# A change to a kernel

A Trainium2 kernel in raw Bass for eight cores. Each change is traced through the code before it is run; then its result is given, and at the end why.

## The inputs

From the reference program:

~~~python
D_MODEL = 1024
BATCH = 1
SEQ = 128
DEPTH = 1
DEC_BATCH = 1
DEC_SEQ = 1024
PAST_LEN = 256
GRID_W = 64
CHUNK = 128
EPS = 1e-6
N_DIR = 2
SSD_D_INNER = 1024
SSD_HEADDIM = 64
SSD_HEADS = SSD_D_INNER // SSD_HEADDIM
SSD_GROUPS = 4
SSD_STATE = 64
SSD_CONV = 3
SSD_CONV_CH = SSD_D_INNER + 2 * SSD_GROUPS * SSD_STATE
ML_HEADS = 8
ML_DV = 128
ML_DK = 64
ML_V_WIDTH = ML_HEADS * ML_DV
ML_QK_WIDTH = ML_HEADS * ML_DK
D_FF = 2816
FFN_CONV = 3
IN_SPLITS = (SSD_D_INNER, SSD_CONV_CH, N_DIR * SSD_HEADS, ML_QK_WIDTH, ML_QK_WIDTH, ML_V_WIDTH,
             ML_V_WIDTH, N_DIR * ML_HEADS, N_DIR * ML_HEADS, 2 * D_MODEL)
IN_COLS = sum(IN_SPLITS)
kernel_name = 'hybrid_ssd_mlstm_diffusion_step'
~~~

The reference program's inputs, by name, type and shape, before any split over the cores:

~~~text
x_prompt: float32 [1, 128, 1024]
x_sample: float32 [1, 1024, 1024]
state_ssd: float32 [1, 1, 2, 16, 64, 64]
state_mlstm_C: float32 [1, 1, 2, 8, 128, 64]
state_mlstm_n: float32 [1, 1, 2, 8, 64]
state_mlstm_m: float32 [1, 1, 2, 8]
c: float32 [1, 1024]
c_ctx: float32 [1024]
w_ada: float32 [1, 1024, 6144]
b_ada: float32 [1, 6144]
norm_mix: float32 [1, 1024]
w_in: float32 [1, 1024, 7744]
ssd_conv_w: float32 [1, 3, 1536]
ssd_conv_b: float32 [1, 1536]
ssd_dt_bias: float32 [1, 2, 16]
ssd_a_log: float32 [1, 2, 16]
ssd_d: float32 [1, 16]
ssd_norm: float32 [1, 1024]
w_o_ssd: float32 [1, 1024, 1024]
ml_i_bias: float32 [1, 2, 8]
ml_f_bias: float32 [1, 2, 8]
ml_norm: float32 [1, 1024]
w_o_ml: float32 [1, 1024, 1024]
w_out: float32 [1, 1024, 1024]
norm_ffn: float32 [1, 1024]
w_up: float32 [1, 1024, 5632]
ffn_conv_w: float32 [1, 3, 3, 2816]
ffn_conv_b: float32 [1, 2816]
w_down: float32 [1, 2816, 1024]
final_norm: float32 [1024]
~~~

## The kernel

This version passes the check below. Parts that the changes do not touch are left out, as marked.

~~~python
from contextlib import ExitStack
import numpy as np
import concourse.bass as bass
from concourse import mybir
F32 = mybir.dt.float32
F32R = mybir.dt.float32r
BF16 = mybir.dt.bfloat16
ACT = mybir.ActivationFunctionType
ALU = mybir.AluOpType
AX = mybir.AxisListType
CORES = 8
P = 128
D = 1024
KD = D // P
CTX = 128
LAT = 1024
GRID_W = 64
# ... lines 18 to 20 left out
OWN_L = OWN_R * GRID_W
WIN = OWN_L + 2 * GRID_W
OUTER = LAT - WIN
OWN_C = CTX // CORES
SEL = OWN_C + 2
# ... lines 26 to 28 left out
ALL = T + SEL + EDGE
# ... lines 30 to 32 left out
M = SEL + WIN
# ... lines 34 to 38 left out
NB = 3
AB = ALL // NB
# ... lines 41 to 43 left out
GROUP = 32
MH, DV, DK = 8, 128, 64
# ... lines 46 to 49 left out
FT = FF // P
# ... lines 51 to 63 left out
for _n, _w in (("ident", P), ("le", P), ("gt", P), ("ge", P), ("lt", P), ("ones", P), ("row127", P),
               ("row0", P), ("sign", 1), ("fwd", 1), ("bwd", 1), ("eps", 1), ("half0", 1), ("half1", 1), ("i16", 16),
               ("s8", 2), ("selp", SEL), ("le_sel", SEL), ("ge_sel", SEL), ("lone", 1), ("s36", SEL), ("before", NO), ("after", NO), ("seg_l", SEGS), ("seg_r", SEGS)):
# ... lines 67 to 71 left out
TX, TK, TQ, TZ, TO, TG = 1, 13, 17, 21, 29, 37
TC = TX + 10
NT = 53
SCAN_COLS = ((0, 0, W1), (1, O0, OUTER // 2), (2, O0 + OUTER // 2, OUTER // 2))
# ... lines 76 to 83 left out
RING, OUT_RING, XC_RING, K_RING, V_RING, UP_RING = 4, 3, 3, 3, 3, 4
O_RING = RING
STORED = {"m": 16 * 2, "ssd": 16 * 3, "ml": 16 * 4, "y": 16 * (4 + KD)}
def build(nc, a, o):
    scr = {
# ... lines 89 to 92 left out
        "gate": nc.dram_tensor("scr_gate", [2, P, KD, M], F32).ap(),
        "v": nc.dram_tensor("scr_v", [NA, P, D], F32).ap(),
    }
    with ExitStack() as ctx:
# ... lines 97 to 100 left out
        k["con"] = ctx.enter_context(nc.sbuf_tensor("con", [P, NCON], F32))
# ... lines 102 to 106 left out
        raw = ctx.enter_context(nc.sbuf_tensor("raw", [P, RING, KD, P], F32))
        flat = branch[:, :, :, :].rearrange("p a b c -> p (a b c)")
        early = {"u": flat[:, 0:3 * ALL].rearrange("p (r t) -> p r t", r=3),
                 "out": flat[:, 0:OUT_RING * T].rearrange("p (r t) -> p r t", r=OUT_RING),
                 "stored": [nc.alloc_semaphore(f"stored{i}") for i in range(OUT_RING)],
                 "xc": raw[:, :, :, :].rearrange("p a b c -> p (a b c)")[:, 0:XC_RING * 10 * C].rearrange(
                     "p (r i t) -> p r i t", r=XC_RING, i=10),
                 "xc_in": [nc.alloc_semaphore(f"xc_in{i}") for i in range(XC_RING)]}
        OPEN.clear()
        with ExitStack() as proj:
            cond = proj.enter_context(nc.sbuf_tensor("cond", [P, KD, GROUP], F32))
# ... lines 118 to 124 stand in the diff
        clear_sems(nc)
        ahead = {"raw": raw,
                 "gate": ctx.enter_context(nc.sbuf_tensor("gate_ml", [P, KD, M], F32)),
                 "raw_in": open_sems(nc, *[f"o_raw{i}" for i in range(O_RING)])}
        ahead["gate_in"], = open_sems(nc, "o_gate_ml")
        with ExitStack() as scan:
# ... lines 131 to 142 left out
        place = ctx.enter_context(nc.sbuf_tensor("place", [P, NFC], F32))
        up = {n: ctx.enter_context(nc.sbuf_tensor(f"{n}_u", [P, UP_RING, KD, P], dt)) for n, dt in
              (("raw", F32), ("wh", F32R), ("wl", F32R))}
        up["raw_in"] = open_sems(nc, *[f"u_raw{i}" for i in range(UP_RING)])
# ... lines 147 to 153 left out
def const(k, name, rows=slice(0, P), n=None, i=0):
    n = n or (P if CC[name] < 8 * P else 1)
    return k["con"][rows, CC[name] + i:CC[name] + i + n]
class Chain:
    def __init__(self, eng, sem):
        self.eng, self.sem, self.n = eng, sem, 0
# ... lines 160 to 162 left out
    def sync(self):
        self.eng.wait_ge(self.sem, self.n)
# ... lines 165 to 169 left out
    sems = [nc.alloc_semaphore(n) for n in names]
    OPEN.extend(sems)
    return sems
def clear_sems(nc, first=0):
    nc.clear_and_free_semaphores(OPEN[first:])
    nc.all_engine_barrier()
# ... lines 176 to 181 stand in the diff
        for bank, t0, n in cols:
            ins = pe.matmul(acc[:, bank, 0:n], w, act[:, kt, t0:t0 + n],
                            start=(kt == 0 and s), stop=(last_k and e))
    return ins
def ada_unit(pe, acc, cond, w, n):
    for kk in range(2):
        kt = 2 * (n % 4) + kk
        rows = slice(GROUP * (kt % 4), GROUP * (kt % 4 + 1))
        ins = pe.matmul(acc[rows, :], cond[:, kt, :], w[:, 4 * kk:4 * kk + 4, :], start=(kt < 4), stop=(kt >= 4),
                        skip_group_check=True)
    return ins
def ada_sum(pe, k, pmod, line, b):
    for j in range(4):
        ins = pe.matmul(pmod[:, 4 * b + j, :], line[:, j * P:(j + 1) * P], const(k, "s8", n=2), start=True, stop=True)
    return ins
def norm_mix(nc, a, k, cond, uh, ul, raw, raw_in, first, u):
# ... lines 198 to 215 stand in the diff
            "mod_done", "cond_ready", "scl_ready", "xn_ready", "u_ready", "hi_done", "lo_s", "lo_v", "lo_p", "chain_nm")
        x_in = open_sems(nc, *[f"x_in{i}" for i in range(KD)])
        wa_in = open_sems(nc, *[f"wa_in{i}" for i in range(OWN_RING)])
        unit_done, line_ready, cond_zero, ones_ready = open_sems(
            nc, "unit_done", "line_ready", "cond_zero", "ones_ready")
        block = ctx.enter_context(nc.Block())
        UNITS = 16
        LINES = (0, 2, 1, 3)
        HALF = KD // 2
        def unit(j):
            return 4 * LINES[j // 4] + j % 4
        def low_u_done(eng, i):
            if i < HALF:
                eng.wait_ge(lo_s, i + 1)
            elif i % 2:
                eng.wait_ge(lo_p, (i - HALF) // 2 + 1)
            else:
                eng.wait_ge(lo_v, (i - HALF) // 2 + 1)
        def pmod_at(half, i):
            return pmod[:, half, 2 * i:2 * i + 2]
        PART = ((0, slice(0, S0 + SEL)), (1, slice(S0 + SEL, ALL)))
        def low_part(eng, i):
            eng.wait_ge(hi_done, i + 1)
            return eng.tensor_tensor(ul[:, i, :], u[:, i % 3, :], uh[:, i, :].bitcast(F32), ALU.subtract)
        @block.sync
        def _(sp):
            sp.dma_start(craw[:, :, :], a["cond"]).then_inc(cond_in, 16)
            for i in range(KD):
                sp.dma_start(x[:, i, :], a["xT"][:, i, :]).then_inc(x_in[i], 16)
            sp.dma_start(k["con"][:, :], a["consts"]).then_inc(con_in, 16)
            for j in range(UNITS):
                if j >= OWN_RING:
                    sp.wait_ge(unit_done, j - OWN_RING + 1)
# ... lines 249 to 260 stand in the diff
            act.wait_ge(cond_zero, 1)
            act.activation(cond[:, :, 0:2], craw[:, :, :], ACT.Silu).then_inc(cond_ready, 1)
            for i in range(KD):
                act.wait_ge(x_in[i], 16)
                if i >= 3:
                    act.wait_ge(*((ss_done, (i - 3) // 2 + 1) if (i - 3) % 2 else (sq_used, (i - 3) // 2 + 1)))
                act.activation(sq[:, i % 3, :], x[:, i, :], ACT.Square).then_inc(sq_ready, 1)
            act.wait_ge(ss_done, HALF)
            act.wait_ge(con_in, 16)
            act.activation(rstd[:, :].rearrange("p (b n) -> p b n", n=AB), ss, ACT.Ln, bias=const(k, "eps"), scale=1.0 / D).then_inc(log, 1)
            act.wait_ge(log, 1)
            act.activation(rstd[:, :], rstd[:, :], ACT.Exp, scale=-0.5).then_inc(rstd_ready, 1)
            def line_out(b):
# ... lines 274 to 280 stand in the diff
                scaled = i < HALF
                act.wait_ge(u_ready if scaled else xn_ready, i % HALF + 1)
                for s, t in PART:
# ... lines 284 to 301 stand in the diff
            for p in range(HALF):
                pe.wait_ge(sq_used, p + 1)
                for bank in range(NB):
                    m = pe.matmul(ss[:, bank, :], ones[:, :], sq[:, (2 * p + 1) % 3, bank * AB:(bank + 1) * AB],
# ... lines 306 to 338 stand in the diff
            dve.memset(cond[:, :, :], 0.0).then_inc(cond_zero, 1)
            dve.memset(ones[:, :], 1.0).then_inc(ones_ready, 1)
            for p in range(HALF):
                dve.wait_ge(sq_ready, 2 * p + 2)
                pair = sq[:, (2 * p + 1) % 3, :]
                dve.tensor_tensor(pair, pair, sq[:, 2 * p % 3, :], ALU.add).then_inc(sq_used, 1)
            def modulation(half):
                dve.wait_ge(mod_done, 2 * half + 2)
                dve.wait_ge(par_in, 16)
                i0 = HALF * half
                for n0 in (i0, KD + i0):
                    src = pmod[:, half, 2 * n0:2 * (n0 + HALF)].rearrange("p (i s) -> p i s", s=2)
                    link.put(dve.tensor_tensor(k["mod"][:, n0:n0 + HALF, :], src,
                                               spread(col(k, "b_ada", n0, HALF).unsqueeze(2), [P, HALF, 2]), ALU.add))
                link.sync()
                for s in range(2):
                    dve.scalar_tensor_tensor(out=scl[:, i0:i0 + HALF, s], in0=k["mod"][:, KD + i0:KD + i0 + HALF, s],
                                             scalar=1.0, in1=col(k, "norm_mix", i0, HALF), op0=ALU.add,
                                             op1=ALU.mult).then_inc(scl_ready, 1)
                dve.wait_ge(scl_ready, 2 * half + 2)
            def scaled(i):
                if i >= 3:
                    low_u_done(dve, i - 3)
                for s, t in PART:
                    m = dve.scalar_tensor_tensor(out=u[:, i % 3, t], in0=x[:, i, t], scalar=scl[:, i, s:s + 1],
                                                 in1=rstd[:, t], op0=ALU.mult, op1=ALU.mult)
                m.then_inc(u_ready, 1)
            def shifted_low(i):
                dve.wait_ge(hi_done, i + 1)
                for s, t in PART:
                    m = dve.scalar_tensor_tensor(out=ul[:, i, t], in0=u[:, i % 3, t], scalar=k["mod"][:, i, s:s + 1],
                                                 in1=uh[:, i, t].bitcast(F32), op0=ALU.add, op1=ALU.subtract)
                m.then_inc(lo_s, 1)
            def modulated(i):
                dve.wait_ge(xn_ready, i - HALF + 1)
                low_u_done(dve, i - 3)
                for s, t in PART:
                    m = dve.tensor_scalar(u[:, i % 3, t], x[:, i, t], scl[:, i, s:s + 1], k["mod"][:, i, s:s + 1],
                                          ALU.mult, ALU.add)
                m.then_inc(u_ready, 1)
# ... lines 379 to 399 stand in the diff
            pool.wait_ge(rstd_ready, 1)
            for i in range(HALF, KD):
                pool.tensor_tensor(x[:, i, :], x[:, i, :], rstd[:, :], ALU.mult).then_inc(xn_ready, 1)
            for i in range(HALF + 1, KD, 2):
                pool.wait_ge(u_ready, i + 1)
                low_part(pool, i).then_inc(lo_p, 1)
            pool.wait_ge(lo_p, HALF // 2)
def schedule():
# ... lines 408 to 419 stand in the diff
def tile_cols(i):
    if TC <= i < TK:
        return QUERY_COLS
    return MIX_COLS if i >= TQ else SCAN_COLS
V_BLOCKS, V_WIDTH, V_PARTS = 2, 512, 4
def load_v(sp, a, raw, raw_in, m):
    b, p = m // V_PARTS, m % V_PARTS
    n = len(schedule()[0]) + m
    H = KD // V_PARTS
    sp.dma_start(raw[:, n % RING, :, :].rearrange("p a b -> p (a b)"),
                 a["w_in_v"][b][:, p * H:(p + 1) * H, :].rearrange("p k w -> p (k w)")).then_inc(raw_in[n % RING], 16)
# ... lines 431 to 444 stand in the diff
        ML = slice(32, 48)
        SSD = slice(0, 32)
        row = {n: ctx.enter_context(nc.sbuf_tensor("row_" + n, [48, T], F32)) for n in
               ("a", "b", "e", "u", "l", "sp")}
        row["w"] = ctx.enter_context(nc.sbuf_tensor("row_w", [48, OUTER], F32))
# ... lines 450 to 452 left out
        counted = ctx.enter_context(nc.sbuf_tensor("g_counted", [48, OUTER], F32))
# ... lines 454 to 462 left out
        pg = ctx.enter_context(nc.psum_tensor("pg", [P, 512], F32))
        tok = pg[:, 0:NA * 48].rearrange("p (c r) -> p c r", c=NA)
        tok_m = modbank[:, 96:96 + NC * 16].rearrange("p (c r) -> p c r", c=NC)
        GATE_STEPS = {TQ + 1 + n: name for n, name in enumerate(("dt_ig", "dec", "ecum", "end", "dbc", "outer"))}
        G0 = min(GATE_STEPS)
        hi_done, lo_done, tile_done = first["hi"], first["lo"], first["done"]
        evac_done, mod_done, pad_zero, pad_ready, conv_done, ob_ready, chain, counted_in, v_done, v_used = open_sems(
            nc, "evac_done", "mod2_done", "pad_zero", "pad_ready", "conv_done", "ob_ready", "chain_pc", "counted_in",
            "v_done", "v_used")
        unit_done, line_ready = open_sems(nc, "ada_unit", "ada_line")
        chain_rows, ex, u1, ln_in, ln_out, a_exp, rows_done, tok_done, tok_out, ends_done, em_out = open_sems(
            nc, "chain_rows", "g_exp", "g_u1", "g_ln_in", "g_ln_out", "g_aexp", "rows_done", "g_tok_done",
            "g_tok_out", "g_ends_done", "g_em_out")
        block = ctx.enter_context(nc.Block())
        jobs, units = schedule()
# ... lines 478 to 484 stand in the diff
        V0 = NT - TX
        def v_acc(n):
            return acc[(n // 3 + NT) % 2][:, n % 3, :]
# ... lines 488 to 501 stand in the diff
                return
# ... lines 503 to 520 stand in the diff
                    sp.wait_ge(hi_done, j + 1)
                    sp.wait_ge(lo_done, j + 1)
                else:
                    sp.wait_ge(unit_done, j - 15)
                src = a["w_in_ch"][i] if kind == "w" else a["w_ada"][i]
                sp.dma_start(raw[:, n % RING, :, :], src).then_inc(raw_in[n % RING], 16)
            for n in range(VALL):
                sp.wait_ge(hi_done, NT + n - RING + 1)
                sp.wait_ge(lo_done, NT + n - RING + 1)
                load_v(sp, a, raw, raw_in, n)
            sp.wait_ge(hi_done, NT + VALL)
            sp.wait_ge(lo_done, NT + VALL)
# ... lines 533 to 541 left out
        def arrived(eng, job):
            n = slot[job] if job in slot else len(jobs) + job[1] - NT
            eng.wait_ge(raw_in[n % RING], 16 * (n // RING + 1))
            return raw[:, n % RING, :, :]
        @block.tensor
        def _(pe):
            idn, i16 = const(k, "ident", slice(0, 48), 48), k["con"][ML, CC["i16"]:CC["i16"] + 16]
            quarters = (slice(0, 16), slice(16, 32), slice(32, 40), slice(40, 48))
            def gate_step(i):
                name, n = GATE_STEPS[i], i - G0
                if n == 0:
                    pe.wait_ge(rows_done, 1)
                    pe.wait_ge(line_ready, 8)
# ... lines 555 to 562 left out
                if name in ("ecum", "end"):
                    masks, own = (("le", "ge"), "d") if name == "ecum" else (("gt", "lt"), "w")
                    for j, cols in enumerate(quarters):
                        pe.matmul(tok[:, 0:NC, cols], const(k, masks[j % 2]), g["dec"][:, :, cols], start=(j == 0),
                                  stop=False, skip_group_check=True)
                    for c in range(NC):
                        m = pe.matmul(tok[:, c, 32:48], row[own][ML, c * C:(c + 1) * C], i16, start=False,
                                      stop=(c == NC - 1), skip_group_check=True)
                if name == "dbc":
                    for j, cols in enumerate(quarters):
                        m = pe.matmul(tok[:, 0:NC, cols], const(k, ("row127", "row0")[j % 2]), g["ecum"][:, :, cols],
                                      start=(j == 0), stop=(j == 3), skip_group_check=True)
                if name == "outer":
                    for c in range(NO):
                        pe.transpose(tok[:, c, :], row["l"][:, c * C:(c + 1) * C], idn)
# ... lines 578 to 584 stand in the diff
                    if i >= 2:
                        pe.wait_ge(evac_done, i - 1)
                    hi, lo = weight_slot(i)
                    for kt in range(KD):
                        m = split_product(pe, acc[i % 2], hi[:, kt, :], lo[:, kt, :], uh, ul, kt,
                                          tile_cols(i), kt == KD - 1)
                    m.then_inc(tile_done, 1)
                    if i - 1 in ada_ends:
                        b = ada_ends[i - 1]
                        pe.wait_ge(line_ready, b - 3)
                        ada_sum(pe, k, pmod, line, b).then_inc(mod_done, 1)
                    if i in GATE_STEPS:
                        gate_step(i)
                else:
                    w = arrived(pe, ("ada", i))
                    if i % 4 == 0 and i > 16:
                        pe.wait_ge(line_ready, i // 4 - 4)
                    ada_unit(pe, pg[:, :], cond, w, i).then_inc(unit_done, 1)
            for n, (b, c) in enumerate(VJOBS):
                if n < 2 * 3:
                    pe.wait_ge(evac_done, NT - 1 + n // 3)
                else:
                    pe.wait_ge(ob_ready, V0 + n - 2 * 3 + 1)
                for kt in range(KD):
                    part = NT + V_PARTS * b + kt // H
# ... lines 610 to 613 left out
                    for q, (x, w) in enumerate(((uh, vh), (uh, vl), (ul, vh))):
# ... lines 615 to 620 left out
        def _(act):
# ... lines 622 to 629 left out
            def silu(i):
# ... lines 631 to 633 left out
                w = Q if i >= TC else T
# ... lines 635 to 637 left out
            for i in range(NT):
                for n in weights_at(i):
                    high(n)
                if i - 1 in ada_ends:
                    b = ada_ends[i - 1]
                    act.wait_ge(unit_done, 4 * b - 12)
                    if b > 4:
                        act.wait_ge(mod_done, b - 4)
                    act.activation(line[:, :], pg[:, :], ACT.Copy).then_inc(line_ready, 1)
# ... lines 647 to 663 left out
                act.wait_ge(tile_done, i + 1)
                if i < TX:
                    for rows, dst in ((slice(0, 48), row["a"][:, :]), (slice(64, 80), row["b"][ML, :])):
                        for t, view in PARTS[:2]:
                            act.activation(dst[:, t], view(acc[i % 2])[rows], ACT.Copy)
                        t, view = PARTS[2]
                        m = act.activation(dst[:, t].rearrange("p (b n) -> p b n", b=2), view(acc[i % 2])[rows],
                                           ACT.Copy)
                    m.then_inc(evac_done, 1)
                elif i < TK:
# ... lines 674 to 678 left out
                    act.activation(pad_c[:, i % 2, 1:1 + CTX], ctx_view(acc[i % 2]), ACT.Copy).then_inc(pad_ready, 1)
                    act.activation(pad_l[:, i % 2, 0:WSEG, 1:1 + GRID_W],
                                   win_view(acc[i % 2]).rearrange("p (r w) -> p r w", w=GRID_W),
                                   ACT.Copy).then_inc(pad_ready, 1)
                    if i >= TC:
                        for n, (r, w) in enumerate(((0, 0), (WSEG - 1, 1 + GRID_W))):
                            act.activation(pad_l[:, i % 2, r, w:w + 1], acc[i % 2][:, 0, O0 - 1 + n:O0 + n],
                                           ACT.Copy).then_inc(pad_ready, 1)
                    else:
                        for b in range(2):
                            r0 = WSEG + b * (SEGS - WSEG) // 2
                            act.activation(pad_l[:, i % 2, r0:r0 + (SEGS - WSEG) // 2, 1:1 + GRID_W],
                                           outer_view(acc[i % 2])[:, b, :].rearrange("p (r w) -> p r w", w=GRID_W),
# ... lines 692 to 696 left out
                else:
                    if i == TK:
# ... lines 699 to 701 left out
                    if i >= TZ:
                        act.activation(ob[:, s, 0:M], acc[i % 2][:, 0, 0:M], ACT.Silu if i < TO else ACT.Sigmoid
                                       ).then_inc(ob_ready, 1)
                    else:
                        if i >= TQ:
                            for t, src in ((slice(0, SEL), slice(0, SEL)), (slice(CTX, Q), slice(SEL, M))):
                                m = act.activation(ob[:, s, t], acc[i % 2][:, 0, src], ACT.Copy, scale=DK ** -0.5)
                        else:
                            for t, view in PARTS[:2]:
                                act.activation(ob[:, s, t], view(acc[i % 2]), ACT.Copy)
                            t, view = PARTS[2]
                            m = act.activation(ob[:, s, t].rearrange("p (b n) -> p b n", b=2), view(acc[i % 2]),
# ... lines 714 to 728 left out
        def _(dve):
            link = Chain(dve, chain)
            def low(i):
                w = arrived(dve, ("w", i))
                dve.wait_ge(hi_done, i + 1)
                hi, lo = weight_slot(i)
                dve.tensor_tensor(lo, w, hi.bitcast(F32), ALU.subtract).then_inc(lo_done, 1)
            def conv(i):
# ... lines 737 to 741 left out
                first, last, before, after = xl[:, :, 1], xl[:, :, GRID_W], xl[:, :, 0], xl[:, :, GRID_W + 1]
# ... lines 743 to 763 left out
            def gate_rows():
# ... lines 765 to 793 left out
                fw, bw = const(k, "fwd", ML), const(k, "bwd", ML)
# ... lines 795 to 881 left out
            dve.wait_ge(mod_done, 8)
# ... lines 883 to 917 left out
def ssd(nc, a, k, g, scr, o, branch, ml, early):
    with ExitStack() as ctx:
        x = ctx.enter_context(nc.sbuf_tensor("x_tok", [P, NC, D], F32))
        b = ctx.enter_context(nc.sbuf_tensor("b_tok", [P, NC, SG * SN], F32))
        snap = ctx.enter_context(nc.sbuf_tensor("snap", [P, NC - 1, 512], F32))
        sf = ctx.enter_context(nc.sbuf_tensor("sf", [P, 2, 512], F32))
# ... lines 924 to 956 left out
def ssd_states(nc, a, k, g, scr, o, x, b, snap, sf, f, early):
    with ExitStack() as ctx:
# ... lines 959 to 1048 left out
        def _(pool):
# ... lines 1050 to 1065 left out
            for s in range(OUT_RING):
                pool.wait_ge(early["stored"][s], 16 * len(range(s, NT - TX + V_BLOCKS * NA, OUT_RING)))
        @block.vector
        def _(dve):
# ... lines 1070 to 1091 left out
            first, last = sf[:, 1, :], snap[:, NC - 2, :]
# ... lines 1093 to 1109 left out
def ssd_forward(nc, a, k, g, scr, x, b, snap, sf, f, branch, ml):
    with ExitStack() as ctx:
# ... lines 1112 to 1119 left out
        after = ctx.enter_context(nc.sbuf_tensor("after_s", [P, P], F32R))
# ... lines 1121 to 1189 left out
        def _(pe):
# ... lines 1191 to 1214 left out
            for u in range(STEPS):
                c, r = u // SG, u % SG
                if u < U:
                    if r % 2 == 0:
# ... lines 1219 to 1223 left out
                        else:
# ... lines 1225 to 1227 left out
                            for d in range(2):
                                s = sf[:, c % 2, :] if d == 0 else snap[:, c - 1, :]
                                for gp in range(2):
                                    gh = v % 2
                                    m = pe.matmul(fb[:, d, gp * 256:gp * 256 + 256], cm[:, c % 2, gp, gh, :],
                                                  s[:, gh * 256:gh * 256 + 256], start=True, stop=True,
                                                  skip_group_check=True)
# ... lines 1235 to 1316 left out
        def _(dve):
            link = Chain(dve, chain)
            dve.wait_ge(split_hi, 1)
            dve.tensor_tensor(dl[:, :, :], g["dec"][:, :, 0:SH], dh[:, :, :].bitcast(F32),
                              ALU.subtract).then_inc(split_lo, 1)
# ... lines 1322 to 1429 left out
def mlstm(nc, a, k, g, scr, o, branch, ml, ahead):
    with ExitStack() as ctx:
        kt = ctx.enter_context(nc.sbuf_tensor("k_tok", [P, NC, MH * DK], F32))
        snap = ctx.enter_context(nc.sbuf_tensor("snap_c", [P, NC - 1, 4, DV1], F32))
        cf = ctx.enter_context(nc.sbuf_tensor("cf", [P, 2, 4, DV1], F32))
# ... lines 1435 to 1443 left out
def mlstm_states(nc, a, k, g, scr, o, ml, kt, snap, cf, f):
    with ExitStack() as ctx:
# ... lines 1446 to 1546 left out
        def _(dve):
# ... lines 1548 to 1564 left out
            first, last = cf[:, 1, :, :], snap[:, NC - 2, :, :]
# ... lines 1566 to 1576 left out
def mlstm_forward(nc, a, k, g, scr, v, kt, snap, cf, f, branch, ahead):
    with ExitStack() as ctx:
# ... lines 1579 to 1585 left out
        after = ctx.enter_context(nc.sbuf_tensor("after", [P, 2, P], F32R))
# ... lines 1587 to 1594 left out
        ss = ctx.enter_context(nc.sbuf_tensor("ss_m", [P, 2, MH], F32))
# ... lines 1596 to 1619 left out
        ML = slice(32, 48)
# ... lines 1621 to 1633 left out
        def _(sp):
# ... lines 1635 to 1638 left out
            for i in range(O_RING):
                sp.dma_start(ahead["raw"][:, i, :, :], a["w_o"][i]).then_inc(ahead["raw_in"][i], 16)
# ... lines 1641 to 1674 left out
        def _(pe):
# ... lines 1676 to 1684 left out
            pe.matmul(misc[0:SEL, 64:80], const(k, "selp", n=SEL), g["em"][:, 0, :], start=True, stop=True,
                      skip_group_check=True).then_inc(pick_done, 1)
# ... lines 1687 to 1696 left out
            for w in range(U + 7):
                c, r = w // 4, w % 4
                if w < U:
# ... lines 1700 to 1727 left out
                    if c == 0:
                        pe.matmul(arg[:, w % 2, :, 0:nq], const(k, "ones"), nms[:, heads, :], start=False, stop=False,
                                  skip_group_check=True)
# ... lines 1731 to 1733 left out
                    pe.matmul(arg[:, w % 2, :, 0:nq], negi[:, :], mk[:, d, :, :] if c else mks[:, d, :, :], start=False,
                              stop=True, skip_group_check=True).then_inc(arg_done, 1)
                if 1 <= w <= U:
# ... lines 1737 to 1743 left out
                    for j in range(2):
# ... lines 1745 to 1747 left out
                        for i in range(2):
# ... lines 1749 to 1753 left out
                            if cn >= 1:
                                pe.wait_ge(snap_ready, 1)
                                st = cf[:, cn % 2, h // 2, :] if d == 0 else snap[:, cn - 1, h // 2, :]
                                m = pe.matmul(dst, qw[:, d, h % 2, h // 2, :], st, start=False, stop=True,
                                              skip_group_check=True)
# ... lines 1759 to 1781 left out
        def _(act):
# ... lines 1783 to 1798 left out
            for w in range(U + 7):
# ... lines 1800 to 1832 left out
                if r == 3 and 1 <= c <= NC:
# ... lines 1834 to 1838 left out
                    act.activation(ss[rows, cc % 2, :], ss[rows, cc % 2, :], ACT.Exp, scale=-0.5).then_inc(rs_done, 1)
        @block.vector
        def _(dve):
            link = Chain(dve, chain)
            dve.wait_ge(split_hi, 1)
            dve.tensor_tensor(fl[:, :, :], g["dec"][:, :, 32:48], fh[:, :, :].bitcast(F32),
                              ALU.subtract).then_inc(split_lo, 1)
# ... lines 1846 to 1949 left out
def out_proj(nc, a, k, h, rstd, place, branch, ahead, up, scr):
    with ExitStack() as ctx:
        NT3, WS = 3 * KD, 3
        raw, raw_in, gate_ml, gate_in = ahead["raw"], ahead["raw_in"], ahead["gate"], ahead["gate_in"]
        wh = ctx.enter_context(nc.sbuf_tensor("wh_o", [P, WS, KD, P], F32R))
        wl = ctx.enter_context(nc.sbuf_tensor("wl_o", [P, WS, KD, P], F32R))
        ah = ctx.enter_context(nc.sbuf_tensor("a_hi", [P, 2, KD, M], F32R))
        al = ctx.enter_context(nc.sbuf_tensor("a_lo", [P, 2, KD, M], F32R))
# ... lines 1958 to 1965 left out
        acc = ctx.enter_context(nc.psum_tensor("acc_o", [P, 4, 512], F32))
        ss = ctx.enter_context(nc.psum_tensor("ss_o", [P, 2, 512], F32))
        w_hi, w_lo, a_hi, a_lo, tile_done, out_done, chain, place_in, x_in, gate_s_in = open_sems(
# ... lines 1969 to 1979 left out
        def low_done(eng, i):
            eng.wait_ge(lo_pool if i % 2 else w_lo, i // 2 + 1)
        def low(eng, i):
            eng.wait_ge(w_hi, i + 1)
            eng.tensor_tensor(wl[:, i % WS, :, :], raw[:, i % O_RING, :, :], wh[:, i % WS, :, :].bitcast(F32),
                              ALU.subtract).then_inc(lo_pool if i % 2 else w_lo, 1)
# ... lines 1986 to 1991 left out
        def _(sp):
            for i in range(O_RING, NT3):
                low_done(sp, i - O_RING)
                sp.dma_start(raw[:, i % O_RING, :, :], a["w_o"][i]).then_inc(raw_in[i % O_RING], 16)
                if i >= NT3 - UP_RING:
                    j = i - NT3 + UP_RING
                    sp.dma_start(up["raw"][:, j, :, :], a["w_up"][j]).then_inc(up["raw_in"][j], 16)
# ... lines 1999 to 2022 left out
        def _(act):
            def weight(i):
                act.wait_ge(raw_in[i % O_RING], 16 * (i // O_RING + 1))
                if i >= WS:
                    act.wait_ge(tile_done, i - WS + 1)
                act.activation(wh[:, i % WS, :, :], raw[:, i % O_RING, :, :], ACT.Copy).then_inc(w_hi, 1)
            def moved_first(q):
                act.wait_ge(tile_done, KD)
# ... lines 2031 to 2054 left out
            for i in range(NT3):
# ... lines 2056 to 2075 left out
                if NT3 - UP_RING <= i < NT3 - 1:
                    j = i - NT3 + UP_RING
                    act.wait_ge(up["raw_in"][j], 16)
                    act.activation(up["wh"][:, j, :, :], up["raw"][:, j, :, :], ACT.Copy).then_inc(up["w_hi"], 1)
# ... lines 2080 to 2085 left out
        def _(pe):
            LAG = 3
            def square_sum(q):
                pe.wait_ge(sqh_ready, q + 1)
                return pe.matmul(ss[:, 1, 0:M], const(k, "ones"), sq_h[:, q, :], start=(q == 0), stop=(q == KD - 1),
                                 skip_group_check=True)
            for i in range(NT3):
# ... lines 2093 to 2103 left out
                m.then_inc(tile_done, 1)
# ... lines 2105 to 2115 left out
        def _(dve):
            link = Chain(dve, chain)
            def operand_step(gi, q):
                dve.wait_ge(a_hi, gi * KD + q + 1)
                hi = ah[:, gi % 2, q, :].bitcast(F32)
# ... lines 2121 to 2146 left out
            for i in range(NT3):
# ... lines 2148 to 2162 left out
                if NT3 - UP_RING <= i < NT3 - 1:
                    j = i - NT3 + UP_RING
                    dve.wait_ge(up["w_hi"], j + 1)
                    dve.tensor_tensor(up["wl"][:, j, :, :], up["raw"][:, j, :, :], up["wh"][:, j, :, :].bitcast(F32),
                                      ALU.subtract).then_inc(up["w_lo"], 1)
# ... lines 2168 to 2171 left out
                dve.wait_ge(tile_done, i + 1)
# ... lines 2173 to 2201 left out
def ffn(nc, a, k, h, rstd, place, up_, o):
    with ExitStack() as ctx:
        NU, WR, DR, YR, LAG, READY = 2 * FT, UP_RING, 3, 3, 1, UP_RING - 1
        PER_BANK = 3
        raw, raw_in = up_["raw"], up_["raw_in"]
        wh, wl, w_hi, w_lo = (up_[n] for n in ("wh", "wl", "w_hi", "w_lo"))
# ... lines 2208 to 2210 left out
        dr = ctx.enter_context(nc.sbuf_tensor("raw_d", [P, DR, D], F32))
# ... lines 2212 to 2223 left out
        uacc = ctx.enter_context(nc.psum_tensor("uacc", [P, 4, 512], F32))
# ... lines 2225 to 2227 left out
        d_tok, c_tok, ss = dr[:, 0, :], dr[0:2 * SEL, 1, :], uacc[:, 3, :]
# ... lines 2229 to 2240 left out
        def own(yf):
# ... lines 2242 to 2247 left out
        def _(sp):
            for i in range(NU):
                if i >= UP_RING:
                    sp.wait_ge(w_lo, i - UP_RING + 1)
                    sp.dma_start(raw[:, i % UP_RING, :, :], a["w_up"][i]).then_inc(raw_in[i % UP_RING], 16)
# ... lines 2253 to 2262 left out
        def _(pe):
            def up_step(i, kt):
# ... lines 2265 to 2271 left out
                else:
# ... lines 2273 to 2275 left out
                    m = pe.matmul(dst[:, 0:OWN], l_, u[:, kt, 0, OWN0:M], start=False, stop=last,
                                  skip_group_check=True)
# ... lines 2278 to 2287 left out
            def down(f):
# ... lines 2289 to 2292 left out
                g_, first, last = f % YR, f == 0, f == FT - 1
# ... lines 2294 to 2315 left out
            for i in range(KD):
# ... lines 2317 to 2319 left out
                pe.matmul(down_place(i)[:, OWN_L:OWN], c_tok[:, cols], const(k, "s36", slice(0, 2 * SEL), SEL),
                          start=True, stop=True, skip_group_check=True).then_inc(turned, 1)
# ... lines 2322 to 2326 left out
        def _(act):
            def high(i):
                act.wait_ge(raw_in[i % UP_RING], 16 * (i // UP_RING + 1))
                if i >= WR:
                    act.wait_ge(up_done, i - WR + 1)
                act.activation(wh[:, i % WR, :, :], raw[:, i % UP_RING, :, :], ACT.Copy).then_inc(w_hi, 1)
# ... lines 2333 to 2396 left out
            act.activation(rstd_y[:, :], ss[:, 0:OWN], ACT.Ln, bias=const(k, "eps"), scale=1.0 / D).then_inc(log, 1)
# ... lines 2398 to 2400 left out
        def _(dve):
            link = Chain(dve, chain)
            def scaled(i):
                if i >= 3:
                    dve.wait_ge(u_lo, i - 2)
                for s, t in ((0, CONTEXT), (1, LATENT)):
                    link.put(dve.scalar_tensor_tensor(out=xn[:, i % 3, t], in0=h[:, i, t],
                                                      scalar=k["scl2"][:, i, s:s + 1], in1=rstd[:, t], op0=ALU.mult,
                                                      op1=ALU.mult))
                link.sync()
                dve.scalar_tensor_tensor(out=xn[:, i % 3, CONTEXT], in0=place[:, FC["exists"]:FC["exists"] + SEL],
                                         scalar=shift(i, 0), in1=xn[:, i % 3, CONTEXT], op0=ALU.mult,
                                         op1=ALU.add).then_inc(xn_ready, 1)
            def low_u(i):
# ... lines 2415 to 2418 left out
                dve.tensor_tensor(u[:, i, 1, CONTEXT], xn[:, i % 3, CONTEXT], u[:, i, 0, CONTEXT].bitcast(F32),
                                  ALU.subtract).then_inc(u_lo, 1)
# ... lines 2421 to 2432 left out
            def low(i):
                dve.wait_ge(w_hi, i + 1)
                dve.tensor_tensor(wl[:, i % WR, :, :], raw[:, i % UP_RING, :, :], wh[:, i % WR, :, :].bitcast(F32),
                                  ALU.subtract).then_inc(w_lo, 1)
            def low_down(f):
                dve.wait_ge(d_hi, f + 1)
                dve.tensor_tensor(dl[:, f % DR, :], dr[:, f % DR, :], dh[:, f % DR, :].bitcast(F32),
                                  ALU.subtract).then_inc(d_lo, 1)
# ... lines 2441 to 2531 left out
    after = np.arange(OUTER) < LAT - WIN - w0
# ... lines 2533 to 2557 left out
def lay_out(i):
# ... lines 2559 to 2608 left out
    for core in range(CORES):
# ... lines 2610 to 2612 left out
        t0 = OWN_L * core
# ... lines 2614 to 2616 left out
        own = {"xT": x, "x_ffn": by_channel(x_ffn), "consts": con, "counted": counted, "place": place}
# ... lines 2618 to 2638 left out
~~~

## The check

Each version is built for the chip and then run in the instruction-level simulator with its race detector on. The run must end, and the outputs must be finite and agree with the reference within bounds. A version can fail by a data race, a semaphore race, a deadlock, NaN or inf, wrong values, a read of memory that it has not written, or a refusal by the build. The simulator fills memory that was never written with NaN and refuses most reads of bytes that still belong to an earlier tile.

## Change 1, to the kernel above

~~~diff
--- before.py
+++ after.py
@@ -118,7 +118,9 @@
             uh = proj.enter_context(nc.sbuf_tensor("uh", [P, KD, ALL], F32R))
             ul = proj.enter_context(nc.sbuf_tensor("ul", [P, KD, ALL], F32R))
             raw_in = open_sems(nc, *[f"raw_in{i}" for i in range(RING)])
-            first = {"acc": proj.enter_context(nc.psum_tensor("acc0", [P, 3, 512], F32))}
+            first = {"acc": [proj.enter_context(nc.psum_tensor(f"acc{i}", [P, 3, 512], F32)) for i in range(2)],
+                     "wh": proj.enter_context(nc.sbuf_tensor("wh", [P, FIRST + 1, KD, P], F32R)),
+                     "wl": proj.enter_context(nc.sbuf_tensor("wl", [P, FIRST + 1, KD, P], F32R))}
             first["hi"], first["lo"], first["done"] = open_sems(nc, "w_hi_done", "w_lo_done", "tile_done")
             norm_mix(nc, a, k, cond, uh, ul, raw, raw_in, first, early["u"])
             project(nc, a, k, g, cond, uh, ul, raw, raw_in, first, scr, o, early)
@@ -176,6 +178,7 @@
     del OPEN[first:]
 def spread(x, shape):
     return x.to_broadcast(shape)
+FIRST = 2
 def split_product(pe, acc, wh, wl, ah, al, kt, cols, last_k):
     ins = None
     for w, act, s, e in ((wh, ah, True, False), (wh, al, False, False), (wl, ah, False, True)):
@@ -198,18 +201,18 @@
     with ExitStack() as ctx:
         OWN_RING = 6
         x = ctx.enter_context(nc.sbuf_tensor("x", [P, KD, ALL], F32))
-        own = ctx.enter_context(nc.sbuf_tensor("wa", [P, OWN_RING - RING + 1, KD, P], F32))
-        wa = [raw[:, n, :, :] for n in range(1, RING)] + [own[:, n, :, :] for n in range(OWN_RING - RING + 1)]
-        fw = ctx.enter_context(nc.sbuf_tensor("first_w", [P, 2, KD, P], F32R))
+        own = ctx.enter_context(nc.sbuf_tensor("wa", [P, OWN_RING - RING + FIRST, KD, P], F32))
+        wa = [raw[:, n, :, :] for n in range(FIRST, RING)] + [own[:, n, :, :] for n in range(OWN_RING - RING + FIRST)]
+        wh, wl = first["wh"], first["wl"]
         line = ctx.enter_context(nc.sbuf_tensor("mod_line", [P, 2, 512], F32))
         sq = u
         rstd = ctx.enter_context(nc.sbuf_tensor("rstd", [P, ALL], F32))
         ones = ctx.enter_context(nc.sbuf_tensor("ones_nm", [P, P], F32))
         scl = ctx.enter_context(nc.sbuf_tensor("scl", [P, KD, 2], F32))
         craw = ctx.enter_context(nc.sbuf_tensor("craw", [P, KD, 2], F32))
-        acc = ctx.enter_context(nc.psum_tensor("ada", [P, 2, 512], F32))
-        ss = first["acc"][:, :, 0:AB]
-        pmod = ctx.enter_context(nc.psum_tensor("pmod", [P, 2, 512], F32))
+        acc = ctx.enter_context(nc.psum_tensor("ada", [P, 512], F32))
+        ss = first["acc"][0][:, :, 0:AB]
+        pmod = ctx.enter_context(nc.psum_tensor("pmod", [P, 512], F32))[:, 0:64].rearrange("p (h n) -> p h n", h=2)
         (par_in, con_in, cond_in, sq_ready, sq_used, ss_done, log, rstd_ready, mod_done, cond_ready,
          scl_ready, xn_ready, u_ready, hi_done, lo_s, lo_v, lo_p, chain) = open_sems(
             nc, "par_in", "con_in", "cond_in", "sq_ready", "sq_used", "ss_done", "log", "rstd_ready",
@@ -249,12 +252,17 @@
                 sp.dma_start(wa[j % OWN_RING], a["w_ada"][unit(j)]).then_inc(wa_in[j % OWN_RING], 16)
                 if j == 2:
                     sp.dma_start(k["par"][:, :], a["params"]).then_inc(par_in, 16)
-                if j == UNITS // 2 + 1:
-                    sp.dma_start(raw[:, 0, :, :], first_load(a, 0)).then_inc(raw_in[0], 16)
-            for n in range(1, RING):
-                last = max(j for j in range(UNITS) if j % OWN_RING == n - 1)
+                if j in (5, UNITS // 2 - 1):
+                    n = 0 if j == 5 else 1
+                    sp.dma_start(raw[:, n, :, :], first_load(a, n)).then_inc(raw_in[n], 16)
+            for n in range(FIRST, RING):
+                last = max(j for j in range(UNITS) if j % OWN_RING == n - FIRST)
                 sp.wait_ge(unit_done, last + 1)
                 sp.dma_start(raw[:, n, :, :], first_load(a, n)).then_inc(raw_in[n], 16)
+                if n == FIRST:
+                    sp.wait_ge(first["hi"], 1)
+                    sp.wait_ge(first["lo"], 1)
+                    sp.dma_start(raw[:, 0, :, :], first_load(a, RING)).then_inc(raw_in[0], 16)
         @block.scalar
         def _(act):
             act.wait_ge(cond_in, 16)
@@ -274,7 +282,7 @@
                 if b >= 2:
                     act.wait_ge(mod_done, b - 1)
                 act.wait_ge(unit_done, 4 * b + 4)
-                act.activation(line[:, b % 2, :], acc[:, b % 2, :], ACT.Copy).then_inc(line_ready, 1)
+                act.activation(line[:, b % 2, :], acc[:, :], ACT.Copy).then_inc(line_ready, 1)
             def modulated_high(i):
                 if i % HALF == 0:
                     act.wait_ge(scl_ready, 2 * (i // HALF) + 2)
@@ -284,18 +292,22 @@
                     m = act.activation(uh[:, i, t], (u[:, i % 3, t] if scaled else x[:, i, t]), ACT.Identity,
                                        bias=k["mod"][:, i, s:s + 1], scale=1.0 if scaled else scl[:, i, s:s + 1])
                 m.then_inc(hi_done, 1)
-            for b in range(2):
-                line_out(b)
-            for i in range(2):
+            def weight_high(i):
+                n = weight_at(i)
+                act.wait_ge(raw_in[n % RING], 16 * (n // RING + 1))
+                act.activation(wh[:, i, :, :], raw[:, n % RING, :, :], ACT.Copy).then_inc(first["hi"], 1)
+            line_out(0)
+            weight_high(0)
+            line_out(1)
+            modulated_high(0)
+            weight_high(1)
+            for i in range(1, HALF):
                 modulated_high(i)
-            act.wait_ge(raw_in[0], 16)
-            act.activation(fw[:, 0, :, :], raw[:, 0, :, :], ACT.Copy).then_inc(first["hi"], 1)
-            for i in range(2, HALF):
-                modulated_high(i)
-            for b in range(2, UNITS // 4):
-                line_out(b)
+                if i >= HALF - 2:
+                    line_out(i)
             for i in range(HALF, KD):
                 modulated_high(i)
+            weight_high(2)
         @block.tensor
         def _(pe):
             pe.wait_ge(ones_ready, 1)
@@ -306,33 +318,62 @@
                                   start=(p == 0), stop=(p == HALF - 1))
                 m.then_inc(ss_done, 1)
             pe.wait_ge(cond_ready, 1)
-            def first_tile(kt):
+            def unit_step(j):
+                b = j // 4
+                if j % 4 == 0 and b:
+                    pe.wait_ge(line_ready, b)
+                pe.wait_ge(wa_in[j % OWN_RING], 16 * (j // OWN_RING + 1))
+                ada_unit(pe, acc[:, :], cond, wa[j % OWN_RING], j).then_inc(unit_done, 1)
+            def sum_step(b):
+                pe.wait_ge(line_ready, b + 1)
+                pe.wait_ge(con_in, 16)
+                if b == 2:
+                    pe.wait_ge(scl_ready, 2)
+                for n in range(4):
+                    m = pe.matmul(pmod_at(b // 2, 4 * LINES[b] + n), line[:, b % 2, n * P:(n + 1) * P],
+                                  const(k, "s8", n=2), start=True, stop=True, skip_group_check=True)
+                m.then_inc(mod_done, 1)
+            def dense(kt, i):
                 if kt == 0:
-                    pe.wait_ge(first["hi"], 1)
-                    pe.wait_ge(first["lo"], 1)
+                    pe.wait_ge(first["hi"], i + 1)
+                    pe.wait_ge(first["lo"], i + 1)
                     pe.wait_ge(rstd_ready, 1)
                 pe.wait_ge(hi_done, kt + 1)
                 low_u_done(pe, kt)
-                return split_product(pe, first["acc"], fw[:, 0, kt, :], fw[:, 1, kt, :], uh, ul, kt, SCAN_COLS,
-                                     kt == KD - 1)
-            for j in range(UNITS):
-                b = j // 4
-                if j % 4 == 0 and b >= 2:
-                    pe.wait_ge(line_ready, b - 1)
-                pe.wait_ge(wa_in[j % OWN_RING], 16 * (j // OWN_RING + 1))
-                m = ada_unit(pe, acc[:, b % 2, :], cond, wa[j % OWN_RING], j)
-                m.then_inc(unit_done, 1)
-                if j % 4 == 0 and b or j == UNITS - 1:
-                    bs = b if j == UNITS - 1 else b - 1
-                    pe.wait_ge(line_ready, bs + 1)
-                    pe.wait_ge(con_in, 16)
-                    for n in range(4):
-                        m = pe.matmul(pmod_at(bs // 2, 4 * LINES[bs] + n), line[:, bs % 2, n * P:(n + 1) * P],
-                                      const(k, "s8", n=2), start=True, stop=True)
-                    m.then_inc(mod_done, 1)
-            for kt in range(KD):
-                m = first_tile(kt)
-            m.then_inc(first["done"], 1)
+                m = None
+                for w, x, s, e in ((wh, uh, True, False), (wl, uh, False, False), (wh, ul, False, True)):
+                    for bank, t0, n in SCAN_COLS:
+                        m = pe.matmul(first["acc"][i][:, bank, 0:n], w[:, i, kt, :], x[:, kt, t0:t0 + n],
+                                      start=(kt == 0 and s), stop=(kt == KD - 1 and e), skip_group_check=True)
+                if kt == KD - 1:
+                    m.then_inc(first["done"], 1)
+            for j in range(4):
+                unit_step(j)
+            for j in range(4, 8):
+                unit_step(j)
+                if j == 4:
+                    sum_step(0)
+            sum_step(1)
+            dense(0, 0)
+            dense(0, 1)
+            unit_step(8)
+            unit_step(9)
+            dense(1, 0)
+            dense(1, 1)
+            unit_step(10)
+            unit_step(11)
+            dense(2, 0)
+            for j in range(12, 16):
+                unit_step(j)
+            dense(2, 1)
+            sum_step(2)
+            sum_step(3)
+            for kt in (3, 4):
+                for i in range(2):
+                    dense(kt, i)
+            for i in range(2):
+                for kt in range(5, KD):
+                    dense(kt, i)
         @block.vector
         def _(dve):
             link = Chain(dve, chain)
@@ -379,21 +420,26 @@
                 if i % 2 == 0:
                     dve.wait_ge(u_ready, i + 1)
                     low_part(dve, i).then_inc(lo_v, 1)
+            def weight_low(i):
+                dve.wait_ge(first["hi"], i + 1)
+                dve.tensor_tensor(wl[:, i, :, :], raw[:, weight_at(i) % RING, :, :], wh[:, i, :, :].bitcast(F32),
+                                  ALU.subtract).then_inc(first["lo"], 1)
+            weight_low(0)
             modulation(0)
             dve.wait_ge(rstd_ready, 1)
             scaled(0)
             scaled(1)
-            dve.wait_ge(first["hi"], 1)
-            dve.tensor_tensor(fw[:, 1, :, :], raw[:, 0, :, :], fw[:, 0, :, :].bitcast(F32),
-                              ALU.subtract).then_inc(first["lo"], 1)
+            shifted_low(0)
+            weight_low(1)
             scaled(2)
-            for i in range(HALF):
+            for i in range(1, HALF):
                 shifted_low(i)
-                if i + 3 < HALF:
-                    scaled(i + 3)
+                if i + 2 < HALF:
+                    scaled(i + 2)
             modulation(1)
             for i in range(HALF, KD):
                 modulated(i)
+            weight_low(2)
             dve.wait_ge(lo_v, HALF // 2)
         @block.gpsimd
         def _(pool):
@@ -408,12 +454,14 @@
     jobs, units, n = [], {i: [] for i in range(NT)}, 16
     for i in range(NT):
         jobs.append(("w", i))
-        for _ in range(2 if i <= TC or TK <= i < TQ else 0):
-            if n < 48:
-                units[i].append(n)
-                jobs.append(("ada", n))
-                n += 1
+        for _ in range(2 if 1 <= i < TQ else 0):
+            units[i].append(n)
+            jobs.append(("ada", n))
+            n += 1
+    assert n == 48
     return jobs, units
+def weight_at(i):
+    return schedule()[0].index(("w", i))
 def first_load(a, n):
     kind, i = schedule()[0][n]
     return a["w_in_ch" if kind == "w" else "w_ada"][i]
@@ -431,14 +479,12 @@
 def project(nc, a, k, g, cond, uh, ul, raw, raw_in, first, scr, o, early):
     with ExitStack() as ctx:
         ORING, ob, stored = OUT_RING, early["out"], early["stored"]
-        wh = ctx.enter_context(nc.sbuf_tensor("wh", [P, 2, KD, P], F32R))
-        wl = ctx.enter_context(nc.sbuf_tensor("wl", [P, 2, KD, P], F32R))
+        wh4 = ctx.enter_context(nc.sbuf_tensor("wh4", [P, KD, P], F32R))
+        wl4 = ctx.enter_context(nc.sbuf_tensor("wl4", [P, KD, P], F32R))
         pad_c = ctx.enter_context(nc.sbuf_tensor("pad_c", [P, 2, CTX + 2], F32))
         pad_l = ctx.enter_context(nc.sbuf_tensor("pad_l", [P, 2, SEGS, GRID_W + 2], F32))
         cv = ctx.enter_context(nc.sbuf_tensor("cv", [P, 2, T], F32))
-        acc = [first["acc"], ctx.enter_context(nc.psum_tensor("acc1", [P, 3, 512], F32))]
-        ah = ctx.enter_context(nc.sbuf_tensor("ada_h", [P, 2, KD, P], F32R))
-        al = ctx.enter_context(nc.sbuf_tensor("ada_l", [P, 2, KD, P], F32R))
+        acc = first["acc"]
         line = ctx.enter_context(nc.sbuf_tensor("mod_line2", [P, 512], F32))
         modbank = ctx.enter_context(nc.psum_tensor("pmod2", [P, 512], F32))
         pmod = modbank[:, 0:96].rearrange("p (i s) -> p i s", s=2)
@@ -478,7 +524,7 @@
         ada_ends = {i: n // 4 for i in range(NT) for n in units[i] if n % 4 == 3}
         slot = {job: n for n, job in enumerate(jobs)}
         outs = [i for i in range(NT) if i >= TX]
-        ADA_FREE, SLOTS = 18, 4
+        SLOTS = 4
         VJOBS = [(b, c) for b in range(V_BLOCKS) for c in range(NA)]
         VALL = V_BLOCKS * V_PARTS
         H = KD // V_PARTS
@@ -488,14 +534,12 @@
         def v_part(x):
             return x.rearrange("p a b -> p (a b)").rearrange("p (k w) -> p k w", w=V_WIDTH)
         def weight_slot(i):
-            n = (i - ADA_FREE) % SLOTS
-            if i >= ADA_FREE and n >= 2:
-                return ah[:, n - 2], al[:, n - 2]
-            return wh[:, n % 2], wl[:, n % 2]
+            n = i % SLOTS
+            if n > FIRST:
+                return wh4[:, :, :], wl4[:, :, :]
+            return first["wh"][:, n], first["wl"][:, n]
         def weights_at(i):
-            if i < ADA_FREE + 2:
-                return [i + 1]
-            return [n for n in ([i + 1, i + 2] if i == ADA_FREE + 2 else [i + 2]) if n < NT + V_PARTS]
+            return [i + 2] if FIRST < i + 2 < NT + V_PARTS else []
         def slot_free(eng, i):
             if i == NT + VALL - 1:
                 eng.wait_ge(v_done, NA)
@@ -503,18 +547,15 @@
             if i >= NT + V_PARTS:
                 eng.wait_ge(v_used, i - NT - V_PARTS + 1)
                 return
-            if i >= ADA_FREE + 2:
-                eng.wait_ge(unit_done, 32)
-            last = i - 4 if i >= ADA_FREE + 4 else i - 2
-            if last >= 0:
-                eng.wait_ge(tile_done, last + 1)
+            if i >= SLOTS:
+                eng.wait_ge(tile_done, i - SLOTS + 1)
         def out_slot(i):
             return (i - TX) % ORING, (i - TX) // ORING
         @block.sync
         def _(sp):
             sp.dma_start(counted[:, :], a["counted"]).then_inc(counted_in, 16)
             for n, (kind, i) in enumerate(jobs):
-                if n < RING:
+                if n <= RING:
                     continue
                 was, j = jobs[n - RING]
                 if was == "w":
@@ -578,7 +619,7 @@
                     m = pe.matmul(tok[:, NO, :], const(k, "ones", slice(0, 48)), diag[:, :], start=True, stop=True,
                                   skip_group_check=True)
                 m.then_inc(tok_done, 1)
-            for kind, i in jobs[1:]:
+            for kind, i in jobs[FIRST:]:
                 if kind == "w":
                     pe.wait_ge(hi_done, i + 1)
                     pe.wait_ge(lo_done, i + 1)
~~~

### Trace

1. The diff in order.
   - `build`: `first` now holds two 3-bank accumulators `acc0`/`acc1`, plus `wh` and `wl` of `[P, 3, KD, P]`.
   - `norm_mix` memory: `wa` takes raw slots 2..3 and 4 own slots. `ada` and `pmod` shrink to one bank each.
   - `norm_mix` SP: raw 0 and 1 load at j 5 and 7, raw 2 and 3 after the units, and raw 0 a second time with job 4.
   - `norm_mix` ACT, PE and DVE: three weights are split and two tiles are computed.
   - `schedule`: two ada units after each of tiles 1..16. `weight_at` is new.
   - `project`: four weight slots (three in `first`, one in `wh4`/`wl4`), `weights_at(i)` = `[i + 2]`, a simpler `slot_free`, SP starting at job 5, PE starting at `jobs[2:]`.

2. PSUM. `norm_mix` has 3 + 3 + 1 + 1 = 8 banks; `project` has 6 + `pmod2` + `pg` = 8. The largest `pmod_at` index is 2*15+2 = 32, which fits the view's width of 32. DVE's `modulation(0)` and PE's `sum_step(2)` now share a bank. The Trainium skill's PSUM page calls two engines in one bank and quadrant an error. `if b == 2: pe.wait_ge(scl_ready, 2)` puts PE behind DVE's `link.sync()`, so DVE has finished reading. `modulation(1)` waits for `mod_done` 4, the last sum. This closes.

3. The single `ada` bank. `unit_step(4)` waits for `line_ready` 1, `unit_step(8)` for 2, `unit_step(12)` for 3, so ACT has copied the bank before each reuse. `line[:, b % 2]` is reused at b=2 and 3 behind `mod_done` 1 and 2. The `start` flags clear only the quadrant written, and `dense` works in other banks.

4. Does `norm_mix` lock?
   - ACT `line_out(0)` needs `unit_done` 4. `weight_high(0)` needs raw 0, issued at j=5 with no wait before it. `line_out(1)` needs `unit_done` 8, and PE units 4..7 need only `line_ready` 1.
   - `modulated_high(0)` needs `scl_ready` 2 and `u_ready` 1, which DVE gives after `sum_step(1)`. `weight_high(1)` needs raw 1, issued at j=7 behind `unit_done` 2.
   - PE `dense(0, 1)` needs hi and lo 2; DVE's `shifted_low(0)` and `weight_low(1)` follow `hi_done` 1 and `first["hi"]` 2.
   - `line_out(2)` needs `unit_done` 12, and PE reaches unit 11 after `dense(1, 1)`, which needs `hi_done` 2 and `lo_s` 2. `dense(2, 0)` needs `hi_done` 3, issued before `line_out(2)`.
   - SP's last waits are 13 and 14 units. `weight_high(2)` waits for `raw_in[0]` 32, fed by job 4 after hi and lo 1.
   Nothing here is circular.

5. Does the `ss` sum collide with `dense`? `ss` lies in `first["acc"][0]`, which ACT's Ln reads. `dense(0, i)` waits for `rstd_ready` 1, after both activations. The hazard is covered. Slot reuse of `u` also holds: `scaled(3)` follows `lo_s` 1, and `shifted_low(0)` itself waited for ACT's `hi_done` 1.

6. The hand-over. `tile_done` enters `project` at 2. PE skips w0 and w1. Tile 2 uses `acc[0]` behind `evac_done` 1 and hi/lo 3. Raw 0 is reloaded with job 8 only after hi and lo 3. Weight 3 goes to `wh4`; weight 4 takes slot 0 behind `tile_done` 1. These are sound.

7. The new job list by hand: w0=0, w1=1, a16=2, a17=3, w2=4, a18=5, a19=6, w3=7, a20=8, a21=9, w4=10, a22=11, a23=12, w5=13. The count reaches 48 after tile 16, so the assert holds. `ada_ends` is {2: 4, 4: 5, ..., 16: 11}.

8. First trips of ACT in `project`.
   - i=0: no weight; `tile_done` 1.
   - i=1: `high(3)` needs job 7 in raw 3. SP waits for `unit_done` 17-15 = 2; PE runs a16 and a17 first. It arrives.
   - i=2: `high(4)` needs job 10 in raw 2, replacing job 6 = a19, so `unit_done` 4. PE runs w2, a18 and a19 without any line. It arrives.

9. Question: can `high(5)` at i=3 get its data before line 4 is copied? ACT's order is `for n in weights_at(i): high(n)` and only then `if i - 1 in ada_ends:` with the copy that increments `line_ready`. At i=3, `weights_at(3)` = [5], job 13, raw slot 1, needing `raw_in[1]` at 16*(13//4+1) = 64. SP first issues job 12, whose predecessor is job 8 = a20, so it waits for `unit_done` 5. For job 13 the predecessor is job 9 = a21: `unit_done` 6.

10. PE at that point. After the matmuls of tile 3, `i - 1 in ada_ends` is true (b=4), and it executes `pe.wait_ge(line_ready, b - 3)`, that is 1. a20 comes behind this in the queue, and itself waits for `line_ready` 20//4-4 = 1. So `unit_done` stays at 4.

11. The ring is therefore: ACT in `high(5)` waits for job 13; SP waits for `unit_done` 5; PE waits for `line_ready` 1; that increment stands behind `high(5)` on ACT. Both this `line_ready` and `raw_in` have no other source in the printed lines. The body of `high` is left out; it has to read `raw` for weight 5, and DVE's printed `low` takes the same data through `arrived`. Without a wait, ACT would read a slot not loaded yet.

12. Does the old code have the same ring? Old jobs: w0=0, a16=1, a17=2, w1=3, a18=4, a19=5, w2=6, a20=7, a21=8, w3=9. Line 4 was due at ACT i=2, after `high(3)`, job 9, replacing job 5 = a19: `unit_done` 4, reachable without the line. The new one-tile-further lookahead crosses two units belonging to the next line, which explains the difference.

13. Space. `project` trades 32 KiB for 24 + 8 KiB. `norm_mix` grows by 24 - 8 + 4 = 20 KiB; its total depends on left-out sizes and cannot be formed. This remains a smaller chance of a refusal.

14. Weighing: PSUM sharing, slots and the hand-over hold. The cycle at ACT's i=3 does not depend on timing, since every member is an in-order queue. The forecast is that the run stops early in `project`, with ACT, SP and PE waiting on each other.

Verdict before the run: it deadlocks (chance of passing: 4 in 100).

### Result

The version deadlocked.

~~~text
DeadlockException: Deadlock detected!
simulate(): machine quiescent with 21 timeline(s) still parked — deadlock:
  Core 0: PE waits for ACT, ACT waits for SP, SP waits for PE.
  Core 0: PE is stuck at I-971 (Matmult, kernel.py:198): ada_line (Sem161) is 0 and must be >= 1. ACT I-3503 (Activation, kernel.py:687) would add 1, but comes 2 instructions after I-3500, where ACT is stuck; 7 more instructions would add to it.
  Core 0: ACT is stuck at I-3500 (EventSemaphore, just before kernel.py:666): raw_in1 (Sem108) is 48 and must be >= 64. SP I-582 (DMACopy, kernel.py:567) would add 16, but comes 1 instruction after I-580, where SP is stuck; 19 more instructions would add to it.
  Core 0: SP is stuck at I-580 (DMACopy, kernel.py:567): ada_unit (Sem160) is 4 and must be >= 5. PE I-978 (Matmult, kernel.py:193) would add 1, but comes 6 instructions after I-971, where PE is stuck; 27 more instructions would add to it.
  Core 0: PL is stuck at I-4534 (DMACopy, kernel.py:945): ob_ready (Sem155) is 1 and must be >= 2. ACT I-3513 (Activation, kernel.py:676) would add 1, but comes 9 instructions after I-3500, where ACT is stuck; 68 more instructions would add to it.
  Core 0: DVE is stuck at I-4118 (EventSemaphore, jus
~~~

## Trying a fix

Steps 9 to 11 found this: PE lacks `ada_line` 1, SP lacks `ada_unit` 5, ACT lacks `raw_in1` 64 at `high(5)`. The new `weights_at` set it off. ACT must copy line 4 before `high(5)`; its four units are already reachable.

~~~diff
--- before.py
+++ after.py
@@ -678,6 +678,4 @@
             act.activation(ac[SSD, :], col(k, "a_log", rows=SSD), ACT.Exp).then_inc(a_exp, 1)
             for i in range(NT):
-                for n in weights_at(i):
-                    high(n)
                 if i - 1 in ada_ends:
                     b = ada_ends[i - 1]
@@ -686,4 +684,6 @@
                         act.wait_ge(mod_done, b - 4)
                     act.activation(line[:, :], pg[:, :], ACT.Copy).then_inc(line_ready, 1)
+                for n in weights_at(i):
+                    high(n)
                 if i == TX + 1:
                     act.wait_ge(ex, 1)
~~~

At odd trips 3 to 17 the copy needs only units of tile `i - 1` and an earlier `mod_done`, neither of which needs `high(i + 2)`. Then `line_ready` frees PE for the units of tile `i`, and SP can load job 3i + 4. No count or space changes, and the build already fitted. The remaining risk lies in left-out DVE, gate and V lines under the new lookahead, which this deadlock may have hidden. Chance of passing: 85 in 100.

The patched version passed the check.

The run confirms that the reordered version ends and passes the simulator's check; it was not run on a chip. The patch cures the fault and keeps the two-tile lookahead. At eight trips it gives up starting `high(i + 2)` ahead of the line copy. A shorter lookahead in `weights_at` is another place to mend.

The forecast's "needs only units of tile `i - 1`" is false: `4 * b - 12` also counts those of tile i - 2. Its "job 3i + 4" fails at i=17, where weight 19 is job 51, and tile 17 has no units for `line_ready` to free.

## Why change 1 failed

The deciding rule comes from the queues: a load may not depend, through the job whose ring slot it or an earlier load reuses, on an increment that the waiting engine issues only afterwards. Before the change `high(3)` stood in front of the first copy, and no load up to it reused the slot of a unit of the next line. A chip would hang too, since these are plain semaphore waits; the Trainium skill's page on hangs names unsatisfiable waits as a cause.

The trace in hindsight. Steps 9 to 11 decided it, and step 12 named what protected the old order.

Step 11 rested on the left-out body of `high`. The message shows ACT held at that semaphore, so the assumed wait is there. Step 13 left the space total open; the program was built and simulated, so that doubt is settled. The sharing and hand-over closed in steps 2 to 6 also stand in the patched version, which keeps that code.

To carry over. When a change loads weights further ahead through a ring shared with other jobs, find for each load the job whose slot it and every earlier load in the queue reuse. Then check that none of those needs an increment the waiting engine issues only later.
